# A change to a kernel

A Trainium2 kernel in raw Bass. Each change is traced through the code before it is run; then its result is given, and at the end why.

## The inputs

From the reference program:

~~~python
D_MODEL = 1024
BATCH = 1
SEQ = 256
DEPTH = 2
N_A = DEPTH // 2
N_B = DEPTH - N_A
D_FF = 2816
D_RNN = 1280
N_GATE_BLOCKS = 5
GATE_BW = D_RNN // N_GATE_BLOCKS
CONV_WIDTH = 4
LRU_C = 8.0
N_HEADS = 16
HEAD_DIM = D_MODEL // N_HEADS
DILATION_PAIRS = ((128, 1), (512, 4), (2048, 16))
N_GROUPS = len(DILATION_PAIRS)
DEEPNORM_ALPHA = float((2 * DEPTH) ** 0.25)
DEEPNORM_BETA = float((8 * DEPTH) ** -0.25)
LN_EPS = 1e-5
NEG_INF = -1e30
N_META = 16
CHUNK = 128
PAD = (-N_META) % CHUNK
RET_HEADS = 4
RET_DK = 48
RET_DV = 96
RET_QK = RET_HEADS * RET_DK
RET_W = RET_HEADS * RET_DV
POOL_WINDOWS = (2, 4, 8, 16)
POOL_GROUP = 64
POOL_W = len(POOL_WINDOWS) * POOL_GROUP
FOX_HEADS = 6
FOX_DH = 64
FOX_W = FOX_HEADS * FOX_DH
D_MIX = RET_W + POOL_W + FOX_W
IN_SPLITS = (RET_QK, RET_QK, RET_W, RET_W, POOL_W, FOX_W, FOX_W, FOX_W, FOX_HEADS)
D_IN = sum(IN_SPLITS)
D_FF_2 = -(-8 * D_MODEL // (3 * 256)) * 256
ROPE_BASE = 10000.0
NEG_INF_2 = -1e30
def setup_inputs(seed=0):
    out = dict(first_inputs(seed))
    for name, value in second_inputs(seed + 1).items():
        if name != "x":
            out[name + "_2"] = value
    return out
def setup_inputs(seed=0):
    import zlib
    import numpy as np
    out = dict(_drawn_inputs(seed))
    spreads = {}
    factors = {'rg_conv_b': 5.294,
     'rg_gate_b': 8.0,
     'ln_emb_g_2': 5.212,
     'ln_emb_b_2': 5.05,
     'ret_gn_g_2': 8.0,
     'ln1_g_2': 3.87,
     'ln1_b_2': 3.765,
     'ln2_g_2': 4.111,
     'ln2_b_2': 3.903}
    for name, (base, spread) in spreads.items():
        noise = np.random.default_rng([zlib.crc32(name.encode()), seed]).standard_normal(out[name].shape)
        drawn = base * np.exp(spread * noise) if base else spread * noise
        out[name] = __import__('jax').numpy.asarray(drawn.astype(out[name].dtype))
    for name, factor in factors.items():
        out[name] = (out[name] * factor).astype(out[name].dtype)
    return out
~~~

## The kernel

This version passes the check below. Parts that the changes do not touch are left out, as marked.

~~~python
import numpy as np
import concourse.bass as bass
from concourse import mybir
P = 128
D = 1024
KD = D // P
SEQ = 256
META = 16
TOK = SEQ + META
FF = 2816
KF = FF // P
HALF_F = KF // 2
# ... lines 13 to 20 left out
H_PARTS = ((0, 5), (5, 8), (8, 10))
# ... lines 22 to 29 left out
TOKEN_TILES = (slice(0, P), slice(P, SCORES))
# ... lines 31 to 44 left out
CENTRE_OF = [c for c, (first, end) in enumerate(CENTRE_PARTS) for _ in range(first, end)]
# ... lines 46 to 59 left out
MIX_SLOT = {t: s for s, t in enumerate(MIX_ORDER)}
# ... lines 61 to 86 left out
class Stage:
    def __init__(self, name, chunks, tiles, units):
        self.name, self.chunks, self.tiles, self.units = name, chunks, tiles, units
        self.cols = tiles * P
        self.n0 = self.u0 = 0
def plan():
# ... lines 93 to 99 left out
    n, u = 0, SLOTS
    for st in s:
        st.n0, st.u0 = n, u
        n += st.chunks
        u += st.units
    for a, b in zip(s, s[1:]):
        a.next = b
    s[-1].next = None
    return s
def build(nc, x_in, meta_in, par_in, con_in, bias_in, con2_in, poolw_in, weights, out):
    fp32, fp32r = mybir.dt.float32, mybir.dt.float32r
    ALU, ACT = mybir.AluOpType, mybir.ActivationFunctionType
    AX = mybir.AxisListType
    stages = plan()
    by_name = {st.name: st for st in stages}
    first = -(-nc.sbuf_base // 32) * 32
    slab_bytes = nc.sbuf_usable_end - first - 64
    slab = nc.sbuf_tensor("slab", [P, slab_bytes // 4], fp32)
    slab.__enter__()
    cursor = [first]
    def place(name, free, dtype=fp32):
        t = nc.alloc_sbuf_tensor_at(name, [P, *free], dtype, offset=cursor[0])
        cursor[0] += -(-4 * int(np.prod(free)) // 32) * 32
        assert cursor[0] <= first + slab_bytes, name
        return t
    raw = [place(f"raw{i}", [CHUNK]) for i in range(SLOTS)]
    whi = [place(f"whi{i}", [CHUNK], fp32r) for i in range(SLOTS)]
    wlo = [place(f"wlo{i}", [CHUNK], fp32r) for i in range(SLOTS)]
    x_split = place("x_split", [2, KD, TOK], fp32r)
# ... lines 129 to 137 stand in the diff
    h_hi, h_lo = h_split[:, 0], h_split[:, 1]
    con = place("con", [3 * P])
    ident, ones_d, ones_head = con[:, 0:P], con[:, P:2 * P], con[:, 2 * P:3 * P]
    par = place("par", [N_PAR])
    ab = place("ab", [N_LN * KD])
    eps = place("eps", [1])
    sums = place("sums", [2, TOK])
    msq = place("msq", [3])
    var_t = place("var_t", [3])
    std_t = place("std_t", [3])
    rstd_t = place("rstd_t", [3])
    spare = place("spare", [1])
    frow = place("frow", [2, TOK])
    sgate = place("sgate", [2, TOK])
    prod = place("prod", [2, TOK])
    spc = place("spc", [KR])
    nspc = place("nspc", [KR])
    lser = place("lser", [5, KR])
    mix_at = cursor[0]
    uc = place("uc", [KR, SEQ])
    dec = place("dec", [KR, SEQ])
    tnh = place("tnh", [KR, SEQ])
    ybr = place("ybr", [KR, SEQ])
    cursor[0] = mix_at
    kT = place("kT", [KD, SEQ])
    v_tok = place("v_tok", [2, D])
    qT = place("qT", [2, GROUPS, SEQ])
    dist = place("dist", [GROUPS, SCORES])
    s_even = place("s_even", [2, GROUPS, SCORES])
# ... lines 167 to 172 left out
    cursor[0] = hhi_at + KD * TOK * 4
    s_odd = place("s_odd", [2, GROUPS, SCORES])
    assert cursor[0] <= hlo_at
    s_pair = (s_even, s_odd)
    cursor[0] = mix_at
# ... lines 178 to 183 left out
    cursor[0] = sq_at
    upad = place("upad", [2, CONV - 1 + SEQ])
    a2 = place("a2", [KR // 2, SEQ])
    cursor[0] = sq_at
    small = place("small", [2, 2, SEQ])
    whole = place("whole", [2, 2, SEQ])
    cursor[0] = sq_at
    osb = place("osb", [RET_HEADS, TOK])
    vf_at = cursor[0]
# ... lines 193 to 197 left out
    assert cursor[0] <= hhi_at
    cursor[0] = vf_at
    vr = place("vr", [3, TOK])
    cursor[0] = r_at
# ... lines 202 to 205 left out
    cursor[0] = hhi_at + MIX_K * TOK * 4
# ... lines 207 to 209 left out
    assert cursor[0] <= hlo_at
    cursor[0] = hlo_at + MIX_K * TOK * 4
    c_parts = place("c_parts", [TOK], fp32r)
    rot_in_at = cursor[0]
    rot_in = place("rot_in", [4, TOK])
    rtmp = place("rtmp", [2, TOK])
    rot_at = cursor[0]
    rot = place("rot", [4, TOK])
    assert cursor[0] <= hlo_at + KF * TOK * 4
    cursor[0] = rot_at
    sqh = place("sqh", [RET_HEADS, TOK])
    cursor[0] = rot_in_at
    vr_tok = place("vr_tok", [3, RET_HEADS * RET_DV])
    assert cursor[0] <= rot_at
# ... lines 224 to 226 left out
    def sem(name):
        s = nc.semaphore(name)
        sems.append(s)
        return s.__enter__()
    x_landed = [sem(f"x_landed{i}") for i in range(2)]
    par_landed = sem("par_landed")
    inputs_in = sem("inputs_in")
    zeros = sem("zeros")
    bias_landed = sem("bias_landed")
    con2_landed = sem("con2_landed")
    raw_landed = [sem(f"raw_landed{i}") for i in range(SLOTS)]
    w_hi_done = sem("w_hi_done")
    w_lo_done = sem("w_lo_done")
    chunk_used = sem("chunk_used")
    acc_free = sem("acc_free")
    x_hi_done = sem("x_hi_done")
    x_ready = sem("x_ready")
    ax_done = sem("ax_done")
    gate_done = sem("gate_done")
    small_out = sem("small_out")
    gate_whole = sem("gate_whole")
    up_whole = sem("up_whole")
    prod_done = sem("prod_done")
    half_added = sem("half_added")
    h_hi_done = sem("h_hi_done")
    h_ready = sem("h_ready")
    mean_done = sem("mean_done")
    shift_done = sem("shift_done")
    shifted = sem("shifted")
    ax_shifted = sem("ax_shifted")
# ... lines 257 to 263 stand in the diff
    var_ready = sem("var_ready")
    std_done = sem("std_done")
    rstd_done = sem("rstd_done")
    spread = sem("spread")
    xn_done = sem("xn_done")
    y_done = sem("y_done")
    out_landed = sem("out_landed")
    dve_step = sem("dve_step")
    act_step = sem("act_step")
    ser_e = sem("ser_e")
    spc_done = sem("spc_done")
    u_raw = sem("u_raw")
    pad_zero = sem("pad_zero")
    conv_done = sem("conv_done")
    u_hi_done = sem("u_hi_done")
    u_ready = sem("u_ready")
    tanh_done = sem("tanh_done")
    iu_done = sem("iu_done")
    dec_done = sem("dec_done")
    a2_done = sem("a2_done")
    v_arg = sem("v_arg")
    v_root = sem("v_root")
    gelu_done = sem("gelu_done")
    rg_prod = sem("rg_prod")
    rg_hi = sem("rg_hi")
    rg_ready = sem("rg_ready")
    vT_done = sem("vT_done")
    v_copied = sem("v_copied")
    round_scored = sem("round_scored")
# ... lines 293 to 331 left out
    block = block_guard.__enter__()
# ... lines 333 to 346 left out
    def ahead(st, i, j):
        cols = st.cols
        if isinstance(i, int) and SLOTS * i + j + AHEAD >= st.chunks:
            if st.next is None:
                return None
            cols = st.next.cols
        return *at(st, i, j + AHEAD), cols
    def early_split(st, i, j):
        return (st.name == "o" or st.name.startswith("mixo")) and isinstance(i, int) and SLOTS * i + j < 2
# ... lines 356 to 358 left out
    norm_no = {name: n for n, (name, _, _) in enumerate(norms)}
    version, versions = {"start": 0}, 1
    for name, _, kind in norms:
# ... lines 362 to 364 left out
    tok0 = lambda T: TOK - T
    x_of = {}
    now = "start"
    for st in stages:
        x_of[st.name] = version[now]
        if st.name in norm_no:
            now = st.name if st.name in version else "emb"
    tokens = {st.name: SEQ if st.n0 < by_name["mix0"].n0 or st.n0 > by_name["mix1"].n0 else TOK for st in stages}
    h_at = lambda st: META if st.name == "mixo1" else 0
    token_starts = lambda T: [tok0(T) + min(t * P, T - P) for t in range(-(-T // P))]
    two_banks = lambda s: s % 2
    round_bank = lambda n, e: 2 + 2 * (n % 2) + e
    mix_evicted = lambda st, kind, n: st.u0 + MIX_SLOT[kind, n] + 1
# ... lines 378 to 380 left out
    carry = slice(LOGIT_ROW - HD, LOGIT_ROW - HD + LOGIT_ROWS)
    norm_stages = [x[0] for x in norms if x[0] != "emb"]
    behind_norm = {a.next.name for a in stages if a.name in norm_no and a.next}
    acc = lambda bank, T: ps[:, bank, 0:T]
    two_parts = lambda st: st.name[:-1] in ("in", "out") and tokens[st.name] == SEQ
    part = lambda bank, n: ps[:, bank, SEQ * n:SEQ * (n + 1)]
    halves_added = {f: sum(KD - 1 for g in range(f) if tokens[f"out{g}"] == SEQ) for f in range(6)}
    pairs_apart = {f: sum(KF for g in range(f) if tokens[f"in{g}"] == SEQ) for f in range(6)}
    h_base = [KF * f for f in range(6)]
    @block.sync
    def _(sp):
        def load(st, i, j, first=False):
            n, slot, _ = at(st, i, j)
            if not first:
                sp.wait_ge(w_lo_done, n - SLOTS + 1)
            sp.dma_start(raw[slot][:, 0:st.cols], weights[st.name][SLOTS * i + j]).then_inc(raw_landed[slot], 16)
        for st in stages:
            start = 0
            if st.n0 == 0:
                for j in range(SLOTS):
                    load(st, 0, j, first=True)
                    if j < 2:
                        half = slice(KD // 2 * j, KD // 2 * (j + 1))
                        sp.dma_start(r[:, half, META:TOK], x_in[:, half, :]).then_inc(x_landed[j], 16)
                    if j == 1:
                        sp.dma_start(par[:, :], par_in).then_inc(par_landed, 16)
                sp.dma_start(con[:, :], con_in).then_inc(inputs_in, 16)
                sp.dma_start(r[:, :, 0:META], meta_in).then_inc(inputs_in, 16)
                start = 1
            if st.name == "in1":
                sp.wait_ge(rg_ready, len(H_PARTS))
                sp.dma_start(dist[:, :, :], bias_in).then_inc(bias_landed, 16)
            if st.name == "in3":
                sp.wait_ge(at_ready, PAIRS)
                for j in range(SLOTS):
                    load(st, 0, j)
                    part = slice(N_B * j // SLOTS, N_B * (j + 1) // SLOTS)
                    sp.dma_start(con2[:, part], con2_in[:, part]).then_inc(con2_landed, 16)
                sp.dma_start(poolw[:, :, :, ], poolw_in).then_inc(con2_landed, 16)
                start = 1
            full = st.chunks // SLOTS
            if full - start > 1:
                with sp.Fori(start, full) as i:
                    for j in range(SLOTS):
                        load(st, i, j)
            else:
                full = start
            for s in range(SLOTS * full, st.chunks):
                load(st, s // SLOTS, s % SLOTS)
        for k in range(KD):
            sp.wait_ge(y_done, KD + k + 1)
            sp.dma_start(out[:, k, :], r[:, k, META:TOK]).then_inc(out_landed, 16)
        sp.wait_ge(out_landed, 16 * KD)
    @block.tensor
    def _(pe):
        def products(slot, tile, hi, lo, bank, T, start, stop, rows=P):
            w = slice(tile * P, (tile + 1) * P)
# ... lines 438 to 440 left out
        def wide_products(slot, tile, split, bank, start, stop):
            w = slice(tile * P, (tile + 1) * P)
            nc.tensor.matmul(ps[:, bank, :], whi[slot][:, w], split, start=start, stop=False)
            return nc.tensor.matmul(part(bank, 0), wlo[slot][:, w], split[:, 0], start=False, stop=stop)
        def x_tile(k, T):
            return x_hi[:, k, tok0(T):TOK], x_lo[:, k, tok0(T):TOK]
        def x_products(st, slot, k, bank):
            T = tokens[st.name]
            if two_parts(st):
                return wide_products(slot, k, x_split[:, :, k, tok0(T):TOK], bank, k == 0, k == KD - 1)
            return products(slot, k, *x_tile(k, T), bank, T, k == 0, k == KD - 1)
        def from_x(st, i, j, bank, behind, arriving=False):
            n, slot, _ = at(st, i, j)
# ... lines 454 to 468 left out
        def all_from_x(st, behind):
            pe.wait_ge(acc_free, st.u0)
            if st.n0:
                first_chunks(st)
            else:
                for j in range(FIRST):
                    from_x(st, 0, j, j, st.u0, arriving=True)
# ... lines 476 to 478 left out
        def from_h(st, i, j, tiles, ready=None, begun=None):
            first = isinstance(i, int) and i == 0
            todo = [k for k in range(tiles) if not (begun and first and k in begun[j])]
            if len(todo) == tiles:
                pe.wait_ge(acc_free, SLOTS * i + (st.u0 + j - 3))
                pe.wait_ge(w_lo_done, at(st, i, j)[0] + 1)
            for n, k in enumerate(todo):
                if ready and j == 0 and first:
# ... lines 487 to 490 left out
        def h_products(st, i, j, k, start, stop):
            T = tokens[st.name]
            t = slice(h_at(st), h_at(st) + T)
            rows = RET_DV if st.name.startswith("mixo") and k < RET_HEADS else P
            return products(at(st, i, j)[1], k, h_hi[0:rows, k, t], h_lo[0:rows, k, t], j, T, start, stop, rows)
        def begin(st, j, k, first=0):
            if k == first:
                pe.wait_ge(acc_free, st.u0)
                pe.wait_ge(w_lo_done, st.n0 + j + 1)
            h_products(st, 0, j, k, k == first, False)
        def keep_warm(count):
            for _ in range(count):
                nc.tensor.matmul(acc(7, SEQ), h_hi[:, 0, 0:P], h_hi[:, 0, 0:SEQ], start=True, stop=True)
        def shift(st, i, j):
            if isinstance(i, int) and i == 0 and j == (2 if st.chunks == 2 * KD else 1):
                T = tokens[st.name]
                pe.wait_ge(inputs_in, 32)
                pe.wait_ge(acc_free, st.u0 + 1)
                nc.tensor.matmul(acc(7, T), ones_d, r[:, 0, tok0(T):TOK], start=True, stop=True).then_inc(shift_done, 1)
        def ffn(f):
            st = by_name[f"in{f}"]
            all_from_x(st, lambda i, j: 2 * i + (st.u0 + j // 2 - 1))
            so = by_name[f"out{f}"]
            T = tokens[so.name]
            def half(i, j):
                n, slot, _ = at(so, i, j)
                if j % 2 == 0:
                    pe.wait_ge(acc_free, 2 * i + (so.u0 + j // 2 - 1))
                pe.wait_ge(w_lo_done, n + 1)
                for t in range(HALF_F):
# ... lines 521 to 523 left out
                    if two_parts(so) and not (isinstance(i, int) and 4 * i + j >= so.chunks - 2):
# ... lines 525 to 530 left out
        def layer_norm(name):
            n = norm_no[name]
            T = norms[n][1]
            t = slice(tok0(T), TOK)
            starts = token_starts(T)
            started = []
            def means(tile, first=False, last=False):
                return nc.tensor.matmul(acc(4, T), ones_d, tile[:, t], start=first, stop=last)
            def token_means(tile, col, last=False):
                for m, c in enumerate(starts):
# ... lines 541 to 544 left out
            if name == "emb":
# ... lines 546 to 549 left out
                ins.then_inc(mean_done, 1)
                pe.wait_ge(emb_squares, 1)
                ins = token_means(sums[:, 1, :], 4, True)
            else:
                pe.wait_ge(sums_done, norm_stages.index(name) + 1)
                token_means(sums[:, 0, :], 0)
                token_means(sums[:, 1, :], 4)
                pe.wait_ge(acc_free, by_name[name].u0 + by_name[name].units)
                token_means(r[:, KD - 1, :], 0)
                pe.wait_ge(sq_done, KD * (n + 1))
                ins = token_means(sq[:, KD - 1, :], 4, True)
            ins.then_inc(stat_done, 1)
            if name == "emb":
                keep_warm(6)
            else:
                if n:
                    pe.wait_ge(xc_done, CENTRES * n)
                means(sums[:, 0, :], first=True)
                means(r[:, KD - 1, :], last=True).then_inc(mean_done, 1)
            pe.wait_ge(rstd_done, n + 1)
            for m, c in enumerate(starts):
# ... lines 571 to 574 left out
        def recurrent():
            st, so = by_name["rg"], by_name["rg_out"]
            pe.wait_ge(acc_free, st.u0)
            first_chunks(st)
            dense = [s for s, (kind, _) in enumerate(RG_ORDER) if kind != "gate"]
            for s in range(FIRST, st.chunks):
                kind, b = RG_ORDER[s]
                i, j = s // SLOTS, s % SLOTS
                if kind != "gate":
                    c = dense.index(s)
                    from_x(st, i, j, c % 4, st.u0 + (dense[c - 4] + 1 if c >= 4 else 0))
                    continue
                n, slot, _ = at(st, i, j)
                pe.wait_ge(w_lo_done, n + 1)
                if b:
                    pe.wait_ge(acc_free, st.u0 + RG_ORDER.index(("gate", b - 1)) + 1)
# ... lines 591 to 601 left out
            def ready(k):
                for n, (first, _) in enumerate(H_PARTS):
                    if k == first:
                        pe.wait_ge(rg_ready, n + 1)
            steps(pe, so.chunks, lambda i, j: from_h(so, i, j, KR, ready=ready, begun=(early, early, (), ())))
        def keys_values():
            st = by_name["kv"]
            all_from_x(st, lambda i, j: SLOTS * i + (st.u0 + j - 3))
            pe.wait_ge(acc_free, st.u0 + st.units)
            for t in range(2):
                for m in range(KD):
                    last = nc.tensor.transpose(ps[:, 4 + 2 * t + m // 4, (m % 4) * P:(m % 4 + 1) * P],
                                               sq[:, m, t * P:(t + 1) * P], ident)
            last.then_inc(vT_done, 1)
        def attention():
            st = by_name["q"]
            pe.wait_ge(acc_free, st.u0)
            pe.wait_ge(v_copied, 4)
            def query(s):
                if s == 0:
                    first_chunks(st)
                if s >= FIRST:
                    from_x(st, s // SLOTS, s % SLOTS, two_banks(s), st.u0 + s - 1)
            def scores(n):
                hp, g = n // GROUPS, n % GROUPS
                pe.wait_ge(acc_free, st.u0 + n + 1)
                if n >= 2:
                    pe.wait_ge(round_biased, n - 1)
                for queries, keys in ((slice(0, P), slice(0, P)), (slice(P, SEQ), slice(0, SEQ))):
                    for e in range(2):
                        rows = slice(HD * e, HD * (e + 1))
# ... lines 633 to 656 left out
            so = by_name["o"]
# ... lines 658 to 687 left out
        def hybrid(l):
            st = by_name[f"mix{l}"]
            pe.wait_ge(acc_free, st.u0)
            pe.wait_ge(con2_landed, 16 * (SLOTS + 1))
            f0 = FOX_HEADS * l
            def tile(s):
                if s == 0:
                    first_chunks(st)
                if s >= FIRST:
                    from_x(st, s // SLOTS, s % SLOTS, mix_bank(s), st.u0 + max(0, s - (3 if s < 6 else 1)))
            def token_tiles(t):
                return slice(QT_AT[t], QT_AT[t] + QT[t])
            def fox_scores(pair):
# ... lines 701 to 715 left out
                for q in range(3):
                    for h in heads:
                        rows = slice(HD * (h % 2), HD * (h % 2 + 1))
                        nc.tensor.matmul(out(h, q), qf[rows, pair, token_tiles(q)], kf[rows, pair, 0:FOX_COLS[q]],
                                         start=q != 1, stop=False, skip_group_check=True)
                for q in range(3):
                    for h in heads:
                        rows = slice(HD * (h % 2), HD * (h % 2 + 1))
# ... lines 724 to 764 left out
            def ret_scores():
                pe.wait_ge(rot_done, 4 * (l + 1))
                for k in range(3):
                    for half in range(2):
                        for h in range(RET_HEADS):
                            rows = slice(32 * h, 32 * h + 32)
# ... lines 771 to 775 left out
            def ret_values(h):
# ... lines 777 to 779 left out
                by_values(o, vr_tok, slice(RET_DV * h, RET_DV * (h + 1)), decayed(h)).then_inc(ret_o, 1)
# ... lines 781 to 840 left out
            so = by_name[f"mixo{l}"]
# ... lines 842 to 846 left out
                else:
                    pe.wait_ge(at_ready, PAIRS + 3 * l + k - (RET_HEADS + 2) + 1)
            for n, k in enumerate(BEGIN_ORDER):
                if n == 2:
                    fox_values(2)
                ready(k)
                for j in range(2):
                    begin(so, j, k, BEGIN_ORDER[0])
            early = BEGIN_ORDER
            steps(pe, so.chunks, lambda i, j: from_h(so, i, j, MIX_K, ready=ready, begun=(early, early, (), ())))
        pe.wait_ge(zeros, 1)
        for _ in range(8):
            nc.tensor.matmul(acc(7, SEQ), sums[:, 0, 0:P], sums[:, 0, 0:SEQ], start=True, stop=True)
        ffn(0)
        layer_norm("out0")
        recurrent()
        layer_norm("rg_out")
        ffn(1)
        layer_norm("out1")
        keys_values()
        ffn(2)
        layer_norm("out2")
        attention()
        layer_norm("o")
        ffn(3)
        layer_norm("out3")
        layer_norm("emb")
        for l in range(LAYERS_2):
            hybrid(l)
# ... lines 876 to 904 stand in the diff
        def link(ins):
            own[0] += 1
            ins.then_inc(act_step, 1)
            act.wait_ge(act_step, own[0])
        def round_chunk(n, slot, rnd, cols, count=1):
            act.wait_ge(raw_landed[slot], 16 * rnd + 16)
            if not isinstance(n, int) or n >= SLOTS:
                act.wait_ge(chunk_used, n - SLOTS + 1)
            nc.scalar.activation(whi[slot][:, 0:cols], raw[slot][:, 0:cols], ACT.Copy).then_inc(w_hi_done, count)
        def next_chunk(st, i, j, count=1):
            a = ahead(st, i, j)
            if a:
                round_chunk(*a, count)
        def round_ahead(st, i, j, count=1):
            if early_split(st, i, j):
                return
            if st.name in behind_norm and isinstance(i, int) and i == 0:
                if j < 2:
                    next_chunk(st, i, j + 2)
                n, t = last_norm
                for k in range((0, 0, 2, 5)[j], (0, 2, 5, KD)[j]):
                    nc.scalar.activation(ax[:, k, t], r[:, k, t], ACT.Identity, scale=ALPHA,
                                         bias=ab[:, KD * n + k:KD * n + k + 1]).then_inc(ax_done, 1)
            else:
                next_chunk(st, i, j, count)
        last_norm = []
        def before_norm(st):
            nc.scalar.activation(spare[:, :], eps[:, :], ACT.Sqrt)
            if st.next:
                round_chunk(*ahead(st.next, 0, 0))
# ... lines 935 to 948 left out
        def ffn(f):
            st = by_name[f"in{f}"]
            T = tokens[st.name]
# ... lines 952 to 954 left out
            def step(i, j):
                round_ahead(st, i, j)
                if f == 0 and isinstance(i, int) and i and j % 2:
                    first_ax(j // 2)
                if two_parts(st):
                    b = j // 2
                    if j == 2 or (j == 0 and not (isinstance(i, int) and i == 0)):
# ... lines 962 to 965 left out
                        act.wait_ge(gate_whole, 2 * i + (pairs_apart[f] + b + 1))
                        nc.scalar.activation(sgate[:, b, 0:T], whole[:, b, 0, :], ACT.Silu).then_inc(gate_done, 1)
                elif j % 2 == 0:
                    act.wait_ge(chunk_used, SLOTS * i + (st.n0 + j + 1))
                    act.wait_ge(acc_free, 2 * i + (st.u0 + j // 2 - 1))
                    nc.scalar.activation(sgate[:, j // 2, 0:T], acc(j, T), ACT.Silu).then_inc(gate_done, 1)
            steps(act, st.chunks, step, start=1)
            if two_parts(st):
                round_product(st.chunks // SLOTS, -1)
            so = by_name[f"out{f}"]
            def out_step(i, j):
                round_ahead(so, i, j)
                if j % 2:
                    if isinstance(i, int) and SLOTS * i + j == so.chunks - 1:
                        before_norm(so)
                    square(so, 2 * i, j // 2)
            steps(act, so.chunks, out_step, start=1)
        def square(st, i, j):
            T = tokens[st.name]
            t = slice(tok0(T), TOK)
            if isinstance(i, int) and i + j == 0:
                return
            if isinstance(i, int) and i + j == 1:
                act.wait_ge(shifted, norm_stages.index(st.name) + 1)
                nc.scalar.activation(sq[:, 0, t], r[:, 0, t], ACT.Square).then_inc(sq_done, 1)
            act.wait_ge(acc_free, i + (st.u0 + j + 1))
            nc.scalar.activation(sq[:, i + j, t], r[:, i + j, t], ACT.Square).then_inc(sq_done, 1)
        def squares(st):
# ... lines 994 to 1003 stand in the diff
            n = norm_no[name]
            _, T, kind = norms[n]
            t = slice(tok0(T), TOK)
            nt = len(token_starts(T))
            if name == "emb":
                for k in range(KD):
                    act.wait_ge(xc_done, CENTRES * n + CENTRE_OF[k] + 1)
                    nc.scalar.activation(sq[:, k, :], r[:, k, :], ACT.Square).then_inc(sq_done, 1)
            act.wait_ge(stat_done, n + 1)
            if name == "emb":
                nc.scalar.activation(std_t[:, 0:nt], ps[:, 5, 4:4 + nt], ACT.Sqrt, bias=eps[:, 0:1]).then_inc(std_done, 1)
            else:
                ns = norm_stages.index(name)
                nc.scalar.activation(msq[:, 0:nt], ps[:, 5, 0:nt], ACT.Square).then_inc(msq_done, 1)
                act.wait_ge(var_ready, ns + 1)
                nc.scalar.activation(std_t[:, 0:nt], var_t[:, 0:nt], ACT.Sqrt, bias=eps[:, 0:1]).then_inc(std_done, 1)
            nxt = None if name == "out3" else by_name["out3" if name == "emb" else name].next
            if nxt:
                round_chunk(*ahead(nxt, 0, 1))
            b = lambda k: par[:, C_B + KD * n + k:C_B + KD * n + k + 1]
            for k in range(KD):
                act.wait_ge(xn_done, KD * n + k + 1)
                if kind == "x":
                    nc.scalar.activation(x_hi[:, k, t], r[:, k, t], ACT.Identity, bias=b(k)).then_inc(x_hi_done, 1)
                else:
                    nc.scalar.activation(r[:, k, t], r[:, k, t], ACT.Identity, bias=b(k)).then_inc(y_done, 1)
            last_norm[:] = n, t
        def recurrent():
            st = by_name["rg"]
# ... lines 1033 to 1046 left out
            def root(half):
                c = slice(5 * half, 5 * half + 5)
                act.wait_ge(v_arg, half + 1)
                nc.scalar.activation(tnh[:, c, :], tnh[:, c, :], ACT.Sqrt).then_inc(v_root, 1)
            def gelu(part):
                first, end = H_PARTS[part]
                act.wait_ge(acc_free, st.u0 + RG_ORDER.index(("y", end - 1)) + 1)
                nc.scalar.activation(ybr[:, first:end, :], ybr[:, first:end, :], ACT.Gelu_apprx_tanh).then_inc(gelu_done, 1)
            def round_result(part):
                first, end = H_PARTS[part]
                act.wait_ge(rg_prod, part + 1)
                nc.scalar.activation(h_hi[:, first:end, 0:SEQ], dec[:, first:end, :], ACT.Copy).then_inc(rg_hi, 1)
            act.wait_ge(pad_zero, 1)
            for s, (kind, m) in enumerate(RG_ORDER):
# ... lines 1061 to 1065 left out
                if s and RG_ORDER[s - 1][0] == "gate":
                    b = RG_ORDER[s - 1][1]
                    act.wait_ge(spc_done, 1)
                    act.wait_ge(acc_free, st.u0 + s)
# ... lines 1070 to 1104 left out
            squares(by_name["rg_out"])
        def keys_values():
            st = by_name["kv"]
            for s in range(2 * KD):
                round_ahead(st, s // SLOTS, s % SLOTS)
                act.wait_ge(chunk_used, st.n0 + s + 1)
                dst = kT[:, s, :] if s < KD else sq[:, s - KD, 0:SEQ]
# ... lines 1112 to 1117 left out
        def attention():
            st = by_name["q"]
# ... lines 1120 to 1126 left out
            def exps(a):
# ... lines 1128 to 1130 left out
                for t, cols in enumerate(TOKEN_TILES):
# ... lines 1132 to 1144 left out
            for s in range(Q_TILES + 7):
# ... lines 1146 to 1157 left out
                if s in (Q_TILES + 3, Q_TILES + 5):
                    next_chunk(by_name["o"], 0, (s - Q_TILES) // 2 - 1)
                if s < Q_TILES:
                    query_tile(s)
            squares(by_name["o"])
        def hybrid(l):
            st = by_name[f"mix{l}"]
            f0 = FOX_HEADS * l
            lr = slice(LOGIT_ROW, LOGIT_ROW + LOGIT_ROWS)
# ... lines 1167 to 1194 left out
            def exps(h):
# ... lines 1196 to 1199 left out
                for q, (c, n, m) in enumerate(zip(FOX_AT, FOX_COLS, QT)):
# ... lines 1201 to 1203 left out
            def copy_transposed(h):
# ... lines 1205 to 1207 left out
                for k in range(3):
                    c = slice(KEY_AT[k], KEY_AT[k] + KEY_COLS[k])
# ... lines 1210 to 1220 left out
            hd = slice(0, RET_DV)
# ... lines 1222 to 1225 left out
            for s in range(WIN_TILES):
# ... lines 1227 to 1231 left out
                if s == 11:
                    for n, h in enumerate(RET_ORDER):
# ... lines 1234 to 1270 left out
            next_chunk(by_name[f"mixo{l}"], 0, 0)
            round_output(2)
            next_chunk(by_name[f"mixo{l}"], 0, 1)
            squares(by_name[f"mixo{l}"])
# ... lines 1275 to 1294 left out
    @block.vector
    def _(dve):
        own = [0]
        def link(ins):
            own[0] += 1
            ins.then_inc(dve_step, 1)
            dve.wait_ge(dve_step, own[0])
        V = nc.vector
        f = lambda ap: ap.bitcast(fp32)
        def rest_of_chunk(n, slot, rnd, cols):
            dve.wait_ge(w_hi_done, n + 1)
            V.tensor_tensor(wlo[slot][:, 0:cols], raw[slot][:, 0:cols], f(whi[slot][:, 0:cols]),
                            ALU.subtract).then_inc(w_lo_done, 1)
        def rest_ahead(st, i, j):
            if early_split(st, i, j):
                return
            if st.name in behind_norm and isinstance(i, int) and i == 0:
# ... lines 1312 to 1314 left out
            a = ahead(st, i, j)
            if a:
                rest_of_chunk(*a)
        def log1p(part, e, s, s2, p):
            if part == 0:
                link(V.tensor_scalar(s, e, 2.0, None, ALU.add))
# ... lines 1321 to 1325 left out
            else:
                for odd in ((15, 13), (11, 9), (7, 5), (3,))[part - 2]:
                    link(V.scalar_tensor_tensor(p, p, 1.0 / odd, s2, ALU.add, ALU.mult))
        def start():
            V.memset(sums[:, :, :], 0.0).then_inc(zeros, 1)
            link(V.memset(eps[:, :], LN_EPS))
            dve.sem_inc(acc_free, SLOTS)
            rest_of_chunk(0, 0, 0, stages[0].cols)
            for k in range(KD):
# ... lines 1335 to 1337 left out
                if k == 1:
                    rest_of_chunk(1, 1, 0, stages[0].cols)
        def parameters(part):
# ... lines 1341 to 1344 left out
            if part == 3:
                link(V.scalar_tensor_tensor(s, p, 1.0, s, ALU.add, ALU.mult))
                link(V.tensor_scalar(s2, par[:, C_LAM:C_LAM + KR], -1.0, 0.0, ALU.mult, ALU.max))
                link(V.scalar_tensor_tensor(s, s, 2.0, s2, ALU.mult, ALU.add))
                link(V.tensor_scalar(nspc[:, :], s, -8.0, None, ALU.mult))
                V.tensor_scalar(spc[:, :], s, 8.0, None, ALU.mult).then_inc(spc_done, 1)
        def ffn(fn):
            st = by_name[f"in{fn}"]
            T = tokens[st.name]
# ... lines 1354 to 1358 left out
            def step(i, j):
                rest_ahead(st, i, j)
                if fn == 0 and isinstance(i, int) and i:
                    parameters(j)
                if two_parts(st):
                    b = j // 2
                    if j == 2 or (j == 0 and not (isinstance(i, int) and i == 0)):
                        rest_of_product(i, b - 1)
                    dve.wait_ge(small_out, SLOTS * i + (2 * pairs_apart[fn] + j + 1))
                    ins = V.tensor_tensor(whole[:, b, j % 2, :], part(j, 0), small[:, b, j % 2, :], ALU.add)
# ... lines 1369 to 1372 left out
                    dve.wait_ge(acc_free, 2 * i + (st.u0 + b + 1))
                    dve.wait_ge(gate_done, 2 * i + (KF * fn + b + 1))
                    V.tensor_tensor(prod[:, b, 0:T], sgate[:, b, 0:T], whole[:, b, 1, :], ALU.mult).then_inc(prod_done, 1)
                elif j % 2:
# ... lines 1377 to 1379 left out
                    dve.wait_ge(gate_done, 2 * i + (KF * fn + b + 1))
                    V.tensor_tensor(prod[:, b, 0:T], sgate[:, b, 0:T], acc(j, T), ALU.mult).then_inc(acc_free, 1)
                    dve.wait_ge(acc_free, 2 * i + (st.u0 + b + 1))
                    V.tensor_copy(h_hi[:, p, 0:T], prod[:, b, 0:T]).then_inc(h_hi_done, 1)
                    dve.wait_ge(h_hi_done, 2 * i + (h0 + b + 1))
                    V.tensor_tensor(h_lo[:, p, 0:T], prod[:, b, 0:T], f(h_hi[:, p, 0:T]),
                                    ALU.subtract).then_inc(h_ready, 1)
            steps(dve, st.chunks, step, start=1)
            if two_parts(st):
                rest_of_product(st.chunks // SLOTS, -1)
            so = by_name[f"out{fn}"]
            def out_step(i, j):
                rest_ahead(so, i, j)
                if j % 2:
                    add_tile(so, 2 * i, j // 2, j // 2, SLOTS * i + (so.n0 + j + 1), 0.5 if fn < 4 else 1.0)
            steps(dve, so.chunks, out_step, start=1)
        def add_tile(st, i, j, bank, chunks_used, scale):
            T = tokens[st.name]
            t = slice(tok0(T), TOK)
            m = i + j
            first = isinstance(i, int) and m == 0
            last = isinstance(i, int) and m == KD - 1
            def less_shift(tile, signal):
                return V.scalar_tensor_tensor(tile, acc(7, T), float(-KD), tile, ALU.mult, ALU.add).then_inc(signal, 1)
            if first:
                dve.wait_ge(ax_done, KD * (x_of[st.name] + 1))
            if isinstance(i, int) and m == 1:
                dve.wait_ge(shift_done, norm_stages.index(st.name) + 1)
                less_shift(r[:, 0, t], shifted)
# ... lines 1409 to 1422 stand in the diff
                add_tile(st, SLOTS * i, j, j, SLOTS * i + (st.n0 + j + 1), 1.0)
            steps(dve, st.chunks, step)
        def layer_norm(name):
            n = norm_no[name]
            _, T, kind = norms[n]
            t = slice(tok0(T), TOK)
            nt = len(token_starts(T))
            def centre(c):
                k, end = CENTRE_PARTS[c]
                mean = acc(4, T).unsqueeze(1).broadcast_to([P, end - k, T])
                V.tensor_tensor(r[:, k:end, t], r[:, k:end, t], mean, ALU.subtract).then_inc(xc_done, 1)
            if name == "emb":
                dve.wait_ge(mean_done, n + 1)
                for c in range(CENTRES):
                    centre(c)
                for k in range(2, KD, 2):
                    dve.wait_ge(sq_done, KD * n + k + 2)
                    link(V.tensor_tensor(sq[:, 0:2, :], sq[:, 0:2, :], sq[:, k:k + 2, :], ALU.add))
                V.tensor_tensor(sums[:, 1, :], sq[:, 0, :], sq[:, 1, :], ALU.add).then_inc(emb_squares, 1)
            else:
                ns = norm_stages.index(name)
                dve.wait_ge(msq_done, ns + 1)
                V.tensor_tensor(var_t[:, 0:nt], ps[:, 5, 4:4 + nt], msq[:, 0:nt], ALU.subtract).then_inc(var_ready, 1)
            dve.wait_ge(std_done, n + 1)
            V.reciprocal(rstd_t[:, 0:nt], std_t[:, 0:nt]).then_inc(rstd_done, 1)
            if name != "emb":
                dve.wait_ge(mean_done, n + 1)
                centre(0)
            dve.wait_ge(spread, n + 1)
            v = version.get(name, 0)
            for k in range(KD + 1):
# ... lines 1454 to 1459 left out
                if k and kind == "x":
                    c = C_B + KD * n + k - 1
                    dve.wait_ge(x_hi_done, KD * v + k)
                    V.scalar_tensor_tensor(x_lo[:, k - 1, t], r[:, k - 1, t], par[:, c:c + 1], f(x_hi[:, k - 1, t]),
                                           ALU.add, ALU.subtract).then_inc(x_ready, 1)
            if name != "out3":
                nxt = by_name["out3" if name == "emb" else name].next
                if nxt:
                    rest_of_chunk(*ahead(nxt, 0, 1))
        def recurrent():
            st = by_name["rg"]
# ... lines 1471 to 1474 left out
            def convolve(m):
                dve.wait_ge(u_raw, m + 1)
                dve.wait_ge(acc_free, st.u0 + RG_ORDER.index(("u", m)) + 1)
                for j in range(CONV - 1):
                    ins = V.scalar_tensor_tensor(uc[:, m, :], upad[:, m % 2, j:j + SEQ],
                                                 par[:, C_CW + j * KR + m:C_CW + j * KR + m + 1], uc[:, m, :], ALU.mult, ALU.add)
# ... lines 1481 to 1483 left out
            def gate_input(b):
                dve.wait_ge(acc_free, st.u0 + RG_ORDER.index(("gate", b)) + 1)
                c = slice(2 * b, 2 * b + 2)
                V.tensor_tensor(uc[:, c, :], uc[:, c, :], ybr[:, c, :], ALU.mult).then_inc(iu_done, 1)
            def root_argument(half):
                c = slice(5 * half, 5 * half + 5)
                dve.wait_ge(a2_done, half + 1)
                V.scalar_tensor_tensor(tnh[:, c, :], a2[:, :, :], 1.0, tnh[:, c, :], ALU.add, ALU.mult).then_inc(v_arg, 1)
            def scan(half):
                c = slice(5 * half, 5 * half + 5)
                dve.wait_ge(v_root, half + 1)
                link(V.tensor_tensor(uc[:, c, :], uc[:, c, :], tnh[:, c, :], ALU.mult))
                for m in range(5 * half, 5 * half + 5):
                    V.tensor_tensor_scan(tnh[:, m, :], dec[:, m, :], uc[:, m, :], 0.0, ALU.mult, ALU.add).then_inc(dve_step, 1)
                    own[0] += 1
            def product(part):
                c = slice(*H_PARTS[part])
                dve.wait_ge(dve_step, own[0])
                dve.wait_ge(gelu_done, part + 1)
                V.tensor_tensor(dec[:, c, :], tnh[:, c, :], ybr[:, c, :], ALU.mult).then_inc(rg_prod, 1)
            def rest_of_result(part):
                first, end = H_PARTS[part]
                dve.wait_ge(rg_hi, part + 1)
                V.tensor_tensor(h_lo[:, first:end, 0:SEQ], dec[:, first:end, :], f(h_hi[:, first:end, 0:SEQ]),
                                ALU.subtract).then_inc(rg_ready, 1)
            for s, (kind, m) in enumerate(RG_ORDER):
                if (kind, m) in RG_VECTOR:
                    n, slot, rnd, cols = ahead(st, s // SLOTS, s % SLOTS)
# ... lines 1512 to 1539 left out
            add_to_ax(by_name["rg_out"])
        def keys_values():
            st = by_name["kv"]
            steps(dve, st.chunks, lambda i, j: rest_ahead(st, i, j), start=1)
        def attention():
            st = by_name["q"]
            def rest(s):
                rest_ahead(st, s // SLOTS, s % SLOTS)
            def bias_max(n):
# ... lines 1549 to 1553 left out
                for e in range(2):
                    for t, cols in enumerate(TOKEN_TILES):
                        ins = V.tensor_tensor_reduce(s_pair[b][:, e, g, cols], ps[:, round_bank(n, e), cols], dist[:, g, cols],
                                                     -head_slope(2 * hp + e), 3e38, ALU.add, ALU.min, nmax_g[:, b, e, t, g:g + 1])
# ... lines 1558 to 1561 left out
            def sum_groups(a):
# ... lines 1563 to 1567 left out
                link(V.tensor_tensor(s[:, e, 1, :], s[:, e, 1, :], s[:, e, 2, :], ALU.add))
                for t, cols in enumerate(TOKEN_TILES):
                    ins = V.tensor_tensor_reduce(s[:, e, 0, cols], s[:, e, 0, cols], s[:, e, 1, cols], rden[:, b, e, t:t + 1], 0.0,
                                                 ALU.add, ALU.add, total[:, b, e, t:t + 1])
# ... lines 1572 to 1576 left out
            for s in range(Q_TILES + 7):
# ... lines 1578 to 1587 left out
                if s in (Q_TILES + 3, Q_TILES + 5):
                    rest_of_chunk(*ahead(by_name["o"], 0, (s - Q_TILES) // 2 - 1))
            add_to_ax(by_name["o"])
        def hybrid(l):
            st = by_name[f"mix{l}"]
            f0 = FOX_HEADS * l
            lr = slice(LOGIT_ROW, LOGIT_ROW + LOGIT_ROWS)
# ... lines 1595 to 1597 left out
            def cumulative_logits(part):
# ... lines 1599 to 1604 left out
                if part == 7:
                    link(V.tensor_copy(c_parts[lr, :], frow[lr, 1, :]))
                    link(V.scalar_tensor_tensor(c_parts[lr, :], f(c_parts[lr, :]), con2[lr, B_LO:B_LO + 1], frow[lr, 1, :],
                                                ALU.mult, ALU.add))
                    V.tensor_copy(c_parts[carry, :], f(c_parts[lr, :])).then_inc(c_done, 1)
                    return
                link(V.scalar_tensor_tensor(s, p, 1.0, s, ALU.add, ALU.mult))
                link(V.tensor_scalar(s2, sgate[lr, 0, :], 0.0, None, ALU.min))
                link(V.scalar_tensor_tensor(s, s, -2.0, s2, ALU.mult, ALU.add))
                link(V.tensor_tensor_scan(frow[lr, 1, :], con2[lr, B_ONE:B_ONE + TOK], s, 0.0, ALU.mult, ALU.add))
            def mask_max(h):
# ... lines 1616 to 1623 left out
                for q, at in enumerate(((bank, 0), (bank, FOX_AT[1]), (bank + 1, 0))):
                    c, n, m = FOX_AT[q], FOX_COLS[q], QT[q]
                    ins = V.tensor_tensor_reduce(s_fox[0:m, h % 3, c:c + n], ps[0:m, at[0], at[1]:at[1] + n],
                                                 con2[0:m, B_MASK + c:B_MASK + c + n], -1.0, 3e38, ALU.add, ALU.min,
# ... lines 1628 to 1630 left out
                dve.sem_inc(nmax_done, 1)
            def normalise(h):
# ... lines 1633 to 1635 left out
                for q, (c, n, m) in enumerate(zip(FOX_AT, FOX_COLS, QT)):
# ... lines 1637 to 1643 left out
            def rotate(which):
# ... lines 1645 to 1647 left out
                for half, (p, q, op) in enumerate(((cos, sin, ALU.subtract), (sin, cos, ALU.add))):
# ... lines 1649 to 1653 left out
            def pool(part):
                dve.wait_ge(acc_free, mix_evicted(st, "pool", 1))
                end = POOL_PAD + TOK
                both = slice(0, 2)
                tok = slice(POOL_PAD, end)
# ... lines 1659 to 1663 left out
                link(V.tensor_tensor(w_a[:, both, 1:end], up[:, both, 1:end], up[:, both, 0:end - 1], ALU.add))
                link(V.tensor_tensor(w_b[:, both, 3:end], w_a[:, both, 3:end], w_a[:, both, 1:end - 2], ALU.add))
                link(V.tensor_tensor(w_a[:, 1, 7:end], w_b[:, 1, 7:end], w_b[:, 1, 3:end - 4], ALU.add))
                link(V.tensor_tensor(w_b[:, 1, 15:end], w_a[:, 1, 15:end], w_a[:, 1, 7:end - 8], ALU.add))
                half = P // 2
                for m in range(2):
                    V.tensor_copy(w_b[0:half, m, tok], w_a[0:half, m, tok]).then_inc(dve_step, 1)
                    own[0] += 1
                dve.wait_ge(dve_step, own[0])
            def decay(h):
# ... lines 1674 to 1676 left out
                for k in range(3):
                    at = slice(KEY_AT[k], KEY_AT[k] + KEY_COLS[k])
# ... lines 1679 to 1681 left out
            hd = slice(0, RET_DV)
            def centre_values():
                dve.wait_ge(vt2_done, 2 * l + 1)
                by_head = lambda tile: tile.rearrange("p (h d) -> p h d", h=RET_HEADS)
                for t in range(3):
                    ins = V.tensor_reduce(v_sum[0:QT[t], t, :], by_head(ps[0:QT[t], 2 + t, 0:FOX_W]), AX.X, ALU.add, negate=True)
                link(ins)
                for t in range(3):
                    n = QT[t]
                    less = v_sum[0:n, t, :].unsqueeze(2).broadcast_to([n, RET_HEADS, RET_DV])
                    ins = V.scalar_tensor_tensor(by_head(vr_tok[0:n, t, :]), less, 1.0 / RET_DV, by_head(ps[0:n, 2 + t, 0:FOX_W]),
                                                 ALU.mult, ALU.add)
# ... lines 1694 to 1778 left out
            rest_of_chunk(*ahead(by_name[f"mixo{l}"], 0, 0))
            rest_of_output(2)
            rest_of_chunk(*ahead(by_name[f"mixo{l}"], 0, 1))
            add_to_ax(by_name[f"mixo{l}"])
# ... lines 1783 to 1807 left out
def constants():
# ... lines 1809 to 1816 left out
    for g, (window, dilation) in enumerate(DILATIONS):
# ... lines 1818 to 1824 left out
    for h in range(FOX_HEADS):
        for row in (LOGIT_ROW, LOGIT_ROW - HD):
            c2[[row + h, row + FOX_HEADS + h], B_SEL + h * P:B_SEL + (h + 1) * P] = -1.0
# ... lines 1828 to 1846 left out
    for n, w in enumerate(POOL_WINDOWS):
        rows = slice(64 * (n % 2), 64 * (n % 2) + 64)
# ... lines 1849 to 1880 left out
def kernel(**inputs):
# ... lines 1882 to 1921 left out
    for l in range(LAYERS_2):
        for n in range(len(POOL_WINDOWS)):
            s = slice(64 * (n % 2), 64 * (n % 2) + 64)
# ... lines 1925 to 1939 left out
~~~

## The check

Each version is built for the chip and then run in the instruction-level simulator with its race detector on. The run must end, and the outputs must be finite and agree with the reference within bounds. A version can fail by a data race, a semaphore race, a deadlock, NaN or inf, wrong values, a read of memory that it has not written, or a refusal by the build. The simulator fills memory that was never written with NaN and refuses most reads of bytes that still belong to an earlier tile. The race detector takes semaphore waits and drains, with what follows from them, as order. Queue order serves between TensorE's matmuls and transposes, except in the row-tile case below; on another engine it does not order a compute instruction's write after an earlier compute instruction's read, whatever the distance. It also counts as data races, when nothing orders them, two engines on one PSUM bank and 32-partition quadrant, reads included; two matmuls from different row tiles of one tiling mode into one bank and quadrant; and two Pool instructions in which different Q7 cores both read or both write the same 16 partitions, the cores being counted from each operand's start partition. A wait on an engine's compute instruction covers its earlier compute instructions. Most reads of SBUF or PSUM bytes last written under another tensor's name are refused, padding included.

## Change 1, to the kernel above

~~~diff
--- before.py
+++ after.py
@@ -129,9 +129,9 @@
     x_hi, x_lo = x_split[:, 0], x_split[:, 1]
     ax = place("ax", [KD, TOK])
     r_at = cursor[0]
-    r = place("r", [KD, TOK])
-    sq_at = cursor[0]
-    sq = place("sq", [KD, TOK])
+    r_sq = place("r_sq", [2, KD, TOK])
+    r, sq = r_sq[:, 0], r_sq[:, 1]
+    sq_at = r_at + 4 * KD * TOK
     hhi_at = cursor[0]
     hlo_at = hhi_at + KF * TOK * 4
     h_split = place("h_split", [2, KF, TOK], fp32r)
@@ -257,7 +257,6 @@
     xc_done = sem("xc_done")
     emb_squares = sem("emb_squares")
     sums_done = sem("sums_done")
-    pool_step = sem("pool_step")
     stat_done = sem("stat_done")
     msq_done = sem("msq_done")
     sq_done = sem("sq_done")
@@ -876,29 +875,6 @@
             layer_norm(f"mixo{l}")
             ffn(4 + l)
             layer_norm(f"out{4 + l}")
-    @block.gpsimd
-    def _(pool):
-        own = [0]
-        def add(row, t, a, b):
-            own[0] += 1
-            if own[0] > 2:
-                pool.wait_ge(pool_step, own[0] - 2)
-            nc.gpsimd.tensor_tensor(sums[:, row, t], a, b, ALU.add).then_inc(pool_step, 1)
-        for ns, name in enumerate(norm_stages):
-            st, T = by_name[name], tokens[name]
-            t = slice(tok0(T), TOK)
-            n = norm_no[name]
-            if n:
-                pool.wait_ge(stat_done, n)
-                pool.wait_ge(mean_done, n)
-            pool.wait_ge(shifted, ns + 1)
-            for m in range(1, KD - 1):
-                pool.wait_ge(acc_free, st.u0 + m + 1)
-                add(0, t, r[:, 0, t] if m == 1 else sums[:, 0, t], r[:, m, t])
-                pool.wait_ge(sq_done, KD * n + m + 1)
-                add(1, t, sq[:, 0, t] if m == 1 else sums[:, 1, t], sq[:, m, t])
-            pool.wait_ge(pool_step, own[0])
-            pool.sem_inc(sums_done, 1)
     @block.scalar
     def _(act):
         own = [0]
@@ -994,10 +970,10 @@
             def step(i, j):
                 m = SLOTS * i + j
                 round_ahead(st, i, j)
+                if m:
+                    square(st, 0, m - 1)
                 if m == st.chunks - 1:
                     before_norm(st)
-                if m:
-                    square(st, 0, m - 1)
             steps(act, st.chunks, step)
             square(st, 0, st.chunks - 1)
         def layer_norm(name):
@@ -1409,14 +1385,22 @@
             if not first:
                 less_shift(ax[:, m, t], ax_shifted)
                 dve.wait_ge(ax_shifted, i + ((KD - 1) * norm_stages.index(st.name) + j))
-            if last and st.next:
-                rest_of_chunk(*ahead(st.next, 0, 0))
+            if not first and not (isinstance(i, int) and m == 1):
+                dve.wait_ge(sq_done, i + (KD * norm_no[st.name] + j))
+                ins = V.tensor_tensor(sums[:, :, t], sums[:, :, t], r_sq[:, :, i + (j - 1), t], ALU.add)
+                if last:
+                    ins.then_inc(sums_done, 1)
             dve.wait_ge(chunk_used, chunks_used)
             if two_parts(st) and not last:
                 fn = int(st.name[-1])
                 V.scalar_tensor_tensor(ax[:, m, t], part(bank, 1), scale, ax[:, m, t], ALU.mult, ALU.add).then_inc(half_added, 1)
                 dve.wait_ge(half_added, i + (halves_added[fn] + j + 1))
             V.scalar_tensor_tensor(r[:, m, t], acc(bank, T), scale, ax[:, m, t], ALU.mult, ALU.add).then_inc(acc_free, 1)
+            if isinstance(i, int) and m == 1:
+                dve.wait_ge(sq_done, KD * norm_no[st.name] + 1)
+                V.tensor_copy(sums[:, :, t], r_sq[:, :, 0, t])
+            if last and st.next:
+                rest_of_chunk(*ahead(st.next, 0, 0))
         def add_to_ax(st):
             def step(i, j):
                 rest_ahead(st, i, j)
~~~

### Trace

1. The hunks in order.
   - Placement: `r` and `sq` become views of one tensor `r_sq` [2, KD, TOK]. `sq_at` becomes `r_at + 4 * KD * TOK`.
   - Semaphores: `pool_step` is gone.
   - Pool block: removed. It formed `sums` rows 0 and 1 and raised `sums_done`.
   - ACT `squares`: `square(st, 0, m - 1)` now precedes `before_norm(st)`.
   - DVE `add_tile`: accumulates `sums[:, :, t]` from `r_sq`, raises `sums_done` on the last tile, copies row 0 at m = 1, and does `rest_of_chunk` for the next stage after the last add.

2. Placement. One row block is 8*272*4 = 8704 bytes, a multiple of 32. The old layout put `sq` at r_at + 8704 and ended at r_at + 17408; the new one does too. `hhi_at` and every `cursor[0] = sq_at` overlay keep their addresses, and no space is added. `r` is now a slice, as `x_hi = x_split[:, 0]` already is, and printed uses such as `r[:, half, META:TOK]` and `sq[:, 0:2, :]` only index it.

3. Names of bytes. `upad`, `a2`, `small`, `whole` and `osb` lie over the `sq` half. Could a new read of `r_sq[:, :, row, t]` meet bytes last written under those names? It names row `row` of each half, columns t. The `r` half is written by `add_tile`, and the `sq` half by `square` over the same t, both now under `r_sq`. The stride between halves skips the other rows. The new read touches no unwritten column.

4. Which rows are summed? m = 0: nothing. m = 1: copy of row 0. m = 2: `r_sq[:, :, i + (j - 1), t]` is row 1. In the out stages i is passed as 2*i, so loop trip 1 with j = 0 gives row 2 + 0 - 1 = 1, and loop trip 2 with j = 1 gives row 4. m = 7 adds row 6 and signals. The total is rows 0 to 6. PE adds `r[:, KD - 1, :]` and `sq[:, KD - 1, :]` itself, so the sums match the removed block's `range(1, KD - 1)` plus row 0. The copy overwrites the previous norm's contents, including the row 1 that emb left.

5. Is `sq` row m-1 ready? The wait is `sq_done` >= KD*n + m. For n = 1, m = 2 that is 10: 8 from norm 0, then rows 0 and 1. ACT raises it once per row in order, eight per norm, emb included. Row m-1 is squared after `acc_free` reaches st.u0 + m, which is DVE's own write of `r[m-1]`. So the wait covers the `r` half too. At m = 1 the wait KD*n + 1 covers row 0, which ACT squares only after `shifted`; the shifted `r[0]` is therefore what is copied.

6. Accumulation in place on DVE. The Trainium skill's Vector page warns that the pipeline flush does not make a same-engine read-after-write safe. Between the copy at m = 1 and the add at m = 2 stands `less_shift(ax[:, m, t], ax_shifted)` with `dve.wait_ge(ax_shifted, ...)`. That instruction is issued after the copy, and a wait on it covers earlier ones. The value i + 7*ns + j is the count including this very shift: seven per norm, the first being m = 1. The same pair separates m = 2 from 3 and 6 from 7. Each `sums` write is complete before the next read.

7. Deadlock at m = 1, since DVE now waits for ACT's first square. In `squares`, `square(st, 0, 0)` at step 1 returns, and row 0 is squared only in step 2, after `round_ahead(st, 0, 2)`. The unprinted `AHEAD` is taken as 2, which agrees with `next_chunk(st, i, j + 2)` after two pre-rounded chunks. The chunk is then st.n0 + 4. It needs `chunk_used` >= st.n0 + 1, met because tile 0 was consumed. It also needs the raw load, whose wait is `w_lo_done` >= st.n0 + 1, met long before. `shifted` was raised earlier in DVE's m = 1 call. In the out stages ACT squares row 0 at (0, 3), after a chunk st.n0 + 5 that needs `chunk_used` >= st.n0 + 2. DVE also holds back nothing ACT still needs: ACT's own row 1 square comes after row 0 in the queue.

8. Deadlock at a middle and the last tile. In `squares`, m = 5 needs row 4, which ACT squares in step 5 after rounding chunk st.n0 + 7, needing `chunk_used` st.n0 + 4: available. At m = 7 row 6 is wanted. ACT's step 7 rounds next.n0 + 1 (`chunk_used` next.n0 - 2), squares row 6, then goes to `before_norm`, where next.n0 + 2 needs next.n0 - 1. DVE's `rest_of_chunk` for that chunk now comes after its last add, and the last add needs nothing from it. In the out stages row 6 is squared in tile 6's step, ahead of `before_norm`. No cycle appears.

9. What went with the Pool block? It waited `stat_done` n and `mean_done` n before overwriting `sums`. DVE now overwrites. For an ordinary norm DVE has already done `dve.wait_ge(mean_done, n + 1)`, raised after PE's token means and `means(sums[:, 0, :])`, which covers all PE reads of `sums`. For emb, the later `std_done` wait follows ACT's `stat_done`, raised on PE's last `sums` matmul. For the first norm the warm-up matmuls on `sums` precede any `chunk_used`, which DVE awaits before the copy. PE still waits `sums_done` ns + 1; it gets one increment per norm, from DVE alone.

10. Write-after-read on the new reads. DVE reads `r[0..6]` and later writes `r` in `centre(0)`; in between it waits `mean_done`, and PE raised that after waiting `sums_done`. That increment sits on the last add and covers the earlier ones. ACT's later writes to the `sq` area (`kv` tiles, overlays) come after its `stat_done` wait, reached through the same chain. The overlay `small` belongs to the in stage, ahead of the squares.

11. Operands. `tensor_tensor` gets [P, 2, T] fp32 for both SBUF inputs and output, all starting at partition 0, so there is no quadrant mismatch and the hang rule does not apply. Output equals first input exactly. The dynamic row `i + (j - 1)` with j = 0 is i - 1, at least 1 inside the loop if trip 0 is static; `steps` is left out, but `start=1` and the existing `isinstance(i, int)` tests for m = 1 and `last` depend on it.

12. PSUM: no new instruction touches it. `token_means` still begins after row 6 of `r` is evicted, so banks 4 and 5 are entered no earlier in the dependency order than before. The moved `rest_of_chunk` keeps its `w_hi_done` wait and its place in the `w_lo_done` order.

13. Weighing. The riskiest access is the in-place `sums` add on DVE, closed by `dve.wait_ge(ax_shifted, ...)`. Next is overwriting `sums` after PE's reads, closed by the `mean_done` wait. What remains uncertain is only the unseen parts: `steps`, the ends of the blocks, and the register index with a negative constant. The forecast is a pass.

Verdict before the run: it passes the check (chance of passing: 87 in 100).

### Result

The version passed the check. It also gave the right result on a Trainium2 chip.

## Why change 1 passed

A near version read memory that it had not written, or went out of bounds:

~~~text
RuntimeError: Attempt to read data for sbuf tensor r_sq_65 (id: 23) accessed memory that's potentially conflicting with
  - r_63 (line 121, 
~~~

From that version to this one:

~~~diff
--- before.py
+++ after.py
@@ -130,9 +130,7 @@
     ax = place("ax", [KD, TOK])
     r_at = cursor[0]
-    r = place("r", [KD, TOK])
-    sq_at = cursor[0]
-    sq = place("sq", [KD, TOK])
-    r_sq = nc.alloc_sbuf_tensor_at("r_sq", [P, 2, KD, TOK], fp32, offset=r_at)
-    assert sq_at == r_at + 4 * KD * TOK
+    r_sq = place("r_sq", [2, KD, TOK])
+    r, sq = r_sq[:, 0], r_sq[:, 1]
+    sq_at = r_at + 4 * KD * TOK
     hhi_at = cursor[0]
     hlo_at = hhi_at + KF * TOK * 4
~~~

The change was easiest to break at the combined reads: `V.tensor_copy(sums[:, :, t], r_sq[:, :, 0, t])` at m = 1 and `r_sq[:, :, i + (j - 1), t]` afterwards. Each reads one row of `r` and one of `sq` through a single operand. The rule, from the check and the message, is that most reads may not meet bytes last written under another tensor's name.

The passing version keeps to it with `r_sq = place("r_sq", [2, KD, TOK])` and `r, sq = r_sq[:, 0], r_sq[:, 1]`, so the DVE write of `r[:, m, t]` and the ACT write of `sq[:, i + j, t]` carry the name `r_sq`.

The near version placed `r` and `sq` as tensors of their own and laid `r_sq` over them with `alloc_sbuf_tensor_at("r_sq", ..., offset=r_at)`. Its assert proved the addresses equal, but not the names. The message says a read of `r_sq_65` conflicts with `r_63`, which is that alias. It is cut off inside the entry for `r_63`; `sq` was likely next, and the reading instruction is likely the m = 1 copy.

Order is held by `sq_done` before each read, by the `ax_shifted` wait between successive updates of `sums`, and by `mean_done` before the next norm overwrites them; after emb, whose last matmul on `sums` comes after its `mean_done`, the `std_done` wait does this.

The trace in hindsight. The forecast was right. Step 3 decided it: it asked whether the read meets bytes written under another name and found both halves "now under `r_sq`". Steps 5, 6 and 9 close the ordering risks: `sq_done`, `ax_shifted` and `mean_done`, with `std_done` after emb. Step 7 rested on a guess for `AHEAD`, "taken as 2", and step 11 on the left-out `steps`. The result settles, for the simulator, the doubts of step 13 on `steps` and the register index; the chip run agrees in its output.

To carry over. When two buffers are to be read by one operand, check that every writer goes through views of the same tensor that the read names; an assert on equal offsets does not satisfy this checker.
